# A change to a kernel

A Trainium2 kernel in raw Bass. Each change is traced through the code before it is run; then its result is given, and at the end why.

## The inputs

From the reference program:

~~~python
D_MODEL = 2048
BATCH = 1
SEQ = 256
DEPTH = 1
MIX_WIDTH = D_MODEL
HEAD_DIM = 128
SB_HEADS = 8
SB_WIDTH = SB_HEADS * HEAD_DIM
SB_BLOCK = 128
GLA_HEADS = 4
GLA_HEAD_V = HEAD_DIM
GLA_HEAD_K = HEAD_DIM // 2
GLA_WIDTH = GLA_HEADS * GLA_HEAD_V
GLA_KEY_WIDTH = GLA_HEADS * GLA_HEAD_K
GLA_GATE_RANK = 16
GLA_GATE_TAU = 16.0
GLA_CHUNK = 64
SGU_GROUPS = 4
SGU_WIDTH = MIX_WIDTH - SB_WIDTH - GLA_WIDTH
SGU_GROUP_DIM = SGU_WIDTH // SGU_GROUPS
SGU_CHUNK = 128
N_MIX_HEADS = MIX_WIDTH // HEAD_DIM
N_MEM = 256
XA_HEADS = 4
XA_HEAD_DIM = 128
XA_WIDTH = XA_HEADS * XA_HEAD_DIM
EPS = 1e-6
IN_SPLITS = [SB_WIDTH, SB_WIDTH, SB_WIDTH, SB_WIDTH,
             GLA_KEY_WIDTH, GLA_KEY_WIDTH, GLA_WIDTH, GLA_GATE_RANK, GLA_WIDTH,
             SGU_WIDTH, SGU_WIDTH, SGU_WIDTH]
IN_WIDTH = sum(IN_SPLITS)
IN_OFFSETS = [int(o) for o in np.cumsum(IN_SPLITS)[:-1]]
DEPTH_2 = 2
CHUNK = 64
N_A_LAYERS = DEPTH_2 // 2
N_B_LAYERS = DEPTH_2 - N_A_LAYERS
RWKV_HEAD = 64
def setup_inputs(seed=0):
    out = dict(first_inputs(seed))
    for name, value in second_inputs(seed + 1).items():
        if name != "x":
            out[name + "_2"] = value
    return out
def setup_inputs(seed=0):
    import zlib
    import numpy as np
    out = dict(_drawn_inputs(seed))
    spreads = {}
    factors = {'b_gla_gate': 3.434,
     'sgu_norm': 8.0,
     'b_sgu': 2.91,
     'out_norm': 3.677,
     'norm_xattn': 8.0,
     'norm_mem': 8.0,
     'final_norm_2': 21.704,
     'rwkv_w1_2': 4.114,
     'rwkv_w2_2': 4.175,
     'rwkv_a0_2': 2.694,
     'rwkv_k_k_2': 18.804,
     'rwkv_k_a_2': 4.657,
     'rwkv_lnx_w_2': 4.996,
     'rwkv_lnx_b_2': 4.99,
     'kv_norm_2': 16.824,
     'b_f_2': 4.356,
     'ffn_norm_2': 2.698}
    for name, (base, spread) in spreads.items():
        noise = np.random.default_rng([zlib.crc32(name.encode()), seed]).standard_normal(out[name].shape)
        drawn = base * np.exp(spread * noise) if base else spread * noise
        out[name] = __import__('jax').numpy.asarray(drawn.astype(out[name].dtype))
    for name, factor in factors.items():
        out[name] = (out[name] * factor).astype(out[name].dtype)
    return out
~~~

## The kernel

This version passes the check below. Parts that the changes do not touch are left out, as marked.

~~~python
from contextlib import ExitStack
import concourse.bass as bass
from concourse import mybir
F32 = mybir.dt.float32
F32R = mybir.dt.float32r
U8 = mybir.dt.uint8
ACT = mybir.ActivationFunctionType
ALU = mybir.AluOpType
AXX = mybir.AxisListType.X
P = 128
D = 2048
KT = D // P
S = 256
# ... lines 14 to 19 left out
PHASES = [
# ... lines 21 to 30 left out
PHASES = [p for p in PHASES if p[0] not in ("up0", "mlp0", "mlp1")]
_at = [p[0] for p in PHASES].index("rw_o") + 1
PHASES = PHASES[:_at] + mlp_phases(0) + PHASES[_at:] + mlp_phases(1)
STOPS = {1: "out", 2: "xo", 3: "rw_o", 4: "dn0_3", 5: "fo", 6: "dn1_3"}
def two_block_kernel(nc, a, out, stop=6):
    phases = PHASES[:[p[0] for p in PHASES].index(STOPS[stop]) + 1]
    N0, M0, COUNT, n, m = {}, {}, {}, 0, 0
    for name, count, special in phases:
# ... lines 39 to 42 left out
    with ExitStack() as ctx:
# ... lines 44 to 46 left out
        def at(name, tiles_at, shape, dt=F32):
            return nc.alloc_sbuf_tensor_at(name, shape, dt, offset=BASE + tiles_at * TILE)
        X = at("x_resid", 0, [P, KT, S])
        raw = [at(f"w_raw{i}", 16 + 4 * i, [P, HALF, P]) for i in range(4)]
        wh = [at(f"w_high{i}", 32 + 4 * i, [P, HALF, P], F32R) for i in range(4)]
# ... lines 52 to 57 stand in the diff
        def sb(name, shape, dt=F32):
            return ctx.enter_context(nc.sbuf_tensor(name, shape, dt))
        ident, ones, bones, kge = (sb(x, [P, P]) for x in ("ident", "ones", "bones", "kge"))
# ... lines 61 to 69 left out
        rT, gup = sb("gla_r", [16, S]), sb("gate_up", [16, S])
        w_s = G[:, 8:10, :].rearrange("p a (b n) -> p (a b) n", n=P)
        b_s = G[0:1, 10:12, :].rearrange("p a (b n) -> p (a b) n", n=P)
        bf = sb("b_f_sb", [16, 1])
# ... lines 74 to 77 left out
        ps = [ctx.enter_context(nc.psum_tensor(f"proj{i}", [P, 512], F32)) for i in range(2)]
# ... lines 79 to 81 left out
        def sem(name):
            if name not in names:
                names[name] = ctx.enter_context(nc.semaphore(name))
            return names[name]
# ... lines 86 to 92 left out
        def after(event):
            return sem(POSITION[event][0]), POSITION[event][1]
# ... lines 95 to 112 left out
        def tile(t, k):
            return t[:, bass.ds(k, 1), :].rearrange("p a n -> p (a n)") if not isinstance(k, int) else t[:, k, :]
# ... lines 115 to 130 left out
        for layer in range(2):
# ... lines 132 to 141 left out
        def over(eng, name, body, peel=0, tail=0, between=None):
# ... lines 143 to 163 left out
        def phase_done(eng, name):
            m_end = M0[name] + COUNT[name]
            eng.wait_ge(sem("proj_out0"), (m_end + 1) // 2)
            eng.wait_ge(sem("proj_out1"), m_end // 2)
        def split_next(eng, n, nh, pair, last):
            if last:
                return
            for j in range(2):
                slot = 2 * pair + j
                if eng is nc.scalar:
                    eng.wait_ge(sem("w_used"), n * 2 + j + 1)
                    eng.wait_ge(sem(f"w_loaded{slot}"), nh * 16 + 32)
                    eng.activation(wh[slot][:], raw[slot][:], ACT.Copy).then_inc(sem("w_hi"), 1)
                else:
                    eng.wait_ge(sem("w_hi"), n * 2 + j + 5)
                    eng.tensor_tensor(wl[slot][:], raw[slot][:], wh[slot][:].bitcast(F32), ALU.subtract)\
                       .then_inc(sem("w_lo"), 1)
        last_phase = phases[-1][0]
        def stream(eng, name, evac=None, peel=0):
            def run(tail_only):
                def body(t, n, nh, pair, mh, bank):
                    split_next(eng, n, nh, pair, tail_only and isinstance(n, int) and n >= TOTAL - 2)
                    if evac:
                        evac(t, n, mh, bank)
                return body
            over(eng, name, run(name == last_phase), peel=peel, tail=2 if name == last_phase else 0)
        def project(pe, name, hi, lo, groups=None, between=None):
            def body(t, n, nh, pair, mh, bank):
                if not (isinstance(mh, int) and mh == 0):
                    pe.wait_ge(sem(f"proj_out{bank}"), mh)
                for j in range(2):
                    slot = 2 * pair + j
                    pe.wait_ge(sem("w_lo"), n * 2 + j + 1)
                    for k in range(HALF):
# ... lines 198 to 224 stand in the diff
            "mix": (1, X, 0, "norm_mix", (BH, BL), G, 0),
            "xattn": (2, X, 0, "norm_xattn", (AH, AL), G, 0),
            "final1": (3, X, 0, "final_norm", None, G, 0),
            "rwkv": (4, X, 0, "mix_norm", G, G, 16),
            "ffn0": (5, X, 0, "ffn_norm", (AH, AL), G, 0),
            "kv": (6, X, 0, "kv_norm", (AH, AL), G, 48),
# ... lines 231 to 246 left out
        def before(name, cost):
# ... lines 248 to 250 left out
        def squares_pool(pool, name):
            _, src, k0, gain, dst, scr, s0 = NORMS[name]
            base = 17 * list(SUMMED).index(name)
            acc = scr[:, s0, :]
            def body(t, n, nh, pair, mh, bank):
                sq = scr[:, s0 + 1 + bank, :]
                pool.wait_ge(sem(f"proj_out{bank}"), mh + 1)
                settled(pool)
                if isinstance(t, int) and t == 0:
                    pool.memset(acc, 0.0).then_inc(sem("sum_acc"), 1)
                pool.tensor_tensor(sq, tile(X, t), tile(X, t), ALU.mult).then_inc(sem("sum_sq"), 1)
                pool.wait_ge(sem("sum_acc"), t + (base + 1))
                pool.wait_ge(sem("sum_sq"), t + (base // 17 * 16 + 1))
                settled(pool)
                pool.tensor_tensor(acc, acc, sq, ALU.add).then_inc(sem("sum_acc"), 1)
            over(pool, SUMMED[name], body, peel=2)
        def norm_scalar(act, name):
            _, src, k0, gain, dst, scr, s0 = NORMS[name]
# ... lines 269 to 275 left out
            if sums_of(name):
                act.wait_ge(sem("norm_sum"), before(name, sums_of) + 1)
                act.activation(rstd[:, 0, :], q[0][:, 0:S], ACT.Sqrt, scale=1.0 / D, bias=eps[:, 0:1]).then_inc(sem("norm_std"), 1)
# ... lines 279 to 285 left out
        def norm_tensor(pe, name):
            _, src, k0, gain, dst, scr, s0 = NORMS[name]
            if name in SAME:
                return
            if name in SUMMED:
                pe.wait_ge(sem("sum_acc"), 17 * list(SUMMED).index(name) + 17)
                pe.matmul(q[0][:, 0:S], ones[:], scr[:, s0, :], start=True, stop=True).then_inc(sem("norm_sum"), 1)
                return
            for g in range(4):
                pe.wait_ge(sem("norm_sq"), before(name, squares_of) + g + 1)
                for k in range(4):
                    mm = pe.matmul(q[0][:, 0:S], ones[:], scr[:, s0 + 4 * g + k, :], start=g + k == 0, stop=g + k == 6)
            mm.then_inc(sem("norm_sum"), 1)
        def norm_vector(dve, name):
            _, src, k0, gain, dst, scr, s0 = NORMS[name]
# ... lines 301 to 322 left out
        def norm_ready(name):
            return ("norm_done", lambda g: 4 * NIDX[name] + g + 1)
# ... lines 325 to 328 left out
        SCALE = float(P) ** -0.5
# ... lines 330 to 334 left out
        fscr = G[:, 52:64, :]
# ... lines 336 to 347 left out
                    pool.tensor_copy(b["qS"], tile(G, i * 2 + (c["q0"] + s))).then_inc(sem("att_staged"), 1)
# ... lines 349 to 352 left out
        def att_tensor(pe, name):
# ... lines 354 to 356 left out
            with pe.Fori(0, c["heads"] // 2) as i:
# ... lines 358 to 362 left out
                        mm = pe.matmul(o, b["qS"][:, P * t:P * t + P], tile(G, i * 2 + (c["k0"] + s))[:, 0:W[t]],
                                       start=True, stop=not c["causal"])
# ... lines 365 to 380 left out
                for s in range(2):
# ... lines 382 to 385 left out
                    lo = P if c["causal"] else 0
# ... lines 387 to 407 left out
                    act.activation(tile(c["dst"][0], i * 2 + s), q[4 + s][:, S:2 * S], ACT.Copy).then_inc(sem("att_ohi"), 1)
# ... lines 409 to 419 left out
                            o = dve.scalar_tensor_tensor(out=b["S"][:, S * t:S * t + W[t]], in0=q[s][:, S * t:S * t + W[t]],
                                                         scalar=cT[:, t, bass.ds(i * 2 + s, 1)], in1=cm[:, S - W[t]:S],
                                                         op0=ALU.add, op1=ALU.add)
# ... lines 423 to 441 left out
                    dve.tensor_tensor(tile(c["dst"][1], i * 2 + s), q[4 + s][:, S:2 * S],
                                      tile(c["dst"][0], i * 2 + s).bitcast(F32), ALU.subtract).then_inc(sem("att_out"), 1)
        FB = [att_bufs("fa", s) for s in range(2)]
        HB = ATT["fa"]["hb"]
        FW = (P, S)
        def fused(eng, body, first, steps, after_first=None):
# ... lines 448 to 464 left out
        def fused_pool(pool):
            with pool.Fori(0, 8) as i:
                for s in range(2):
                    pool.wait_ge(sem("att_vt"), i * 2 + (HB + s - 1))
                    settled(pool)
                    pool.tensor_copy(FB[s]["vS"], tile(G, i * 2 + (16 + s))).then_inc(sem("att_staged"), 1)
                    pool.tensor_copy(selS[s], ident[0:16, bass.ds(i * 2 + s, 1)].broadcast_to([16, P]))\
                        .then_inc(sem("att_staged"), 1)
        def fused_tensor(pe, project_chunk, forget):
            v = lambda i, s: i * 2 + (s + 1 + HB)
            def scores(i):
                for s in range(2):
                    b = FB[s]
                    pe.wait_ge(sem("att_staged"), i * 4 + (2 * s + 2 + 2 * HB))
                    bank = (M0["fq"] + s) % 2
                    pe.wait_ge(sem(f"proj_out{bank}"), i + ((M0["fq"] + s) // 2 + 1))
                    for t in range(2):
                        o = q[s][:, S * t:S * t + FW[t]]
                        pe.matmul(o, b["qS"][:, P * t:P * t + P], tile(G, i * 2 + s)[:, 0:FW[t]], start=True, stop=False)
                        mm = pe.matmul(o, selS[s], cneg[:, 0:FW[t]], start=False, stop=True)
                    mm.then_inc(sem("att_score"), 1)
            def turned(i):
                for s in range(2):
                    b = FB[s]
                    pe.wait_ge(sem("att_out"), v(i, s))
                    for t in range(2):
                        mm = pe.transpose(q[4 + s][:, P * t:P * t + P], b["vS"][:, P * t:P * t + P], ident[:])
                    mm.then_inc(sem("att_vt"), 1)
                for s in range(2):
                    b = FB[s]
                    pe.wait_ge(sem("att_prob"), v(i, s))
                    for x, at_ in enumerate((0, S, S + P)):
                        mm = pe.transpose(q[2 + s][:, P * x:P * x + P], b["P"][:, at_:at_ + P], ident[:])
                    mm.then_inc(sem("att_pt"), 1)
            def output(i):
                for s in range(2):
                    b = FB[s]
                    pe.wait_ge(sem("att_ptc"), v(i, s))
                    pe.wait_ge(sem("att_vtc"), v(i, s))
                    pe.matmul(q[4 + s][:, S:2 * S], b["vt"][:, 0:P], b["PT"][:, 0:S], start=True, stop=False)
                    pe.matmul(q[4 + s][:, S + P:2 * S], b["vt"][:, P:2 * P], b["PT"][:, S:S + P], start=False, stop=True)\
                        .then_inc(sem("att_o"), 1)
            fused(pe, project_chunk, scores, (turned, output), forget)
        def fused_scalar(act):
# ... lines 509 to 517 left out
            def turned(i):
                for s in range(2):
                    act.wait_ge(sem("att_pt"), v(i, s))
                    act.activation(FB[s]["PT"][:, 0:3 * P], q[2 + s][:, 0:3 * P], ACT.Copy).then_inc(sem("att_ptc"), 1)
            def output(i):
                for s in range(2):
                    act.wait_ge(sem("att_o"), v(i, s))
                    act.activation(tile(AH, i * 2 + s), q[4 + s][:, S:2 * S], ACT.Copy).then_inc(sem("att_ohi"), 1)
            fused(act, lambda t, n, nh, pair, mh, bank: split_next(act, n, nh, pair, False), exps, (turned, output))
        def fused_vector(dve, ready):
            v = lambda i, s: i * 2 + (s + 1 + HB)
            def chunk(t, n, nh, pair, mh, bank):
# ... lines 530 to 536 stand in the diff
                    dve.wait_ge(sem("att_score"), v(i, s))
                    cm = causal[:, :, :].rearrange("p a n -> p (a n)")
                    for t in range(2):
                        row = cT[:, t, bass.ds(i * 2 + s, 1)] if not isinstance(i, int) else cT[:, t, i * 2 + s:i * 2 + s + 1]
                        o = dve.scalar_tensor_tensor(out=b["S"][:, S * t:S * t + FW[t]], in0=q[s][:, S * t:S * t + FW[t]],
                                                     scalar=row, in1=cm[:, S - FW[t]:S], op0=ALU.add, op1=ALU.add)
# ... lines 543 to 547 left out
                        o = dve.tensor_reduce(stat[:, s, t:t + 1], b["S"][:, S * t:S * t + FW[t]], AXX, ALU.max, negate=True)
# ... lines 549 to 558 left out
            def values(i):
                for s in range(2):
                    dve.wait_ge(sem("att_vt"), v(i, s))
                    dve.tensor_copy(FB[s]["vt"], q[4 + s][:, 0:S]).then_inc(sem("att_vtc"), 1)
            def output(i):
                for s in range(2):
                    dve.wait_ge(sem("att_ohi"), v(i, s))
                    dve.tensor_tensor(tile(AL, i * 2 + s), q[4 + s][:, S:2 * S],
                                      tile(AH, i * 2 + s).bitcast(F32), ALU.subtract).then_inc(sem("att_out"), 1)
            fused(dve, chunk, probs, (values, output), ready)
        class Chain:
            def __init__(self, eng, name):
                self.eng, self.sem, self.n = eng, sem(name), 0
            def after(self, ins):
                self.n += 1
                ins.then_inc(self.sem, 1)
                self.eng.wait_ge(self.sem, self.n)
# ... lines 576 to 702 left out
        def gla_vector(dve, ch):
# ... lines 704 to 748 left out
            dve.wait_ge(*after("gl_o"))
            for x in range(2):
                o = dve.tensor_copy(G[:, 32 + 2 * x:34 + 2 * x, :], q[x][:, :].rearrange("p (a n) -> p a n", a=2))
            o.then_inc(*once("gl_out"))
        def gla_tensor(pe):
            rows_done = Chain(pe, "rows_done")
            keys = project(pe, "xkv", AH, AL, norm_ready("mem"))
            pe.wait_ge(sem("sb_out"), 10)
            for j in range(2):
                mm = pe.matmul(q[0][:, S * j:S * j + S], gup[:, P * j:P * j + P], rT[:, :], start=True, stop=True)
            mm.then_inc(*once("gl_z"))
            for h in range(4):
                for x in range(2):
# ... lines 762 to 764 left out
            for lv, l in enumerate([1, 2, 3, 4, 5, 6, 7, 8, 0], 1):
# ... lines 766 to 770 left out
                kk, qq = (gl_K[l % 2], gl_Q[l % 2]) if l else (G[:, 34:36, :], G[:, 32:34, :])
# ... lines 772 to 792 left out
        def sgu_scalar(act, ch):
            act.wait_ge(*after("gl_out"))
            for h, lo in ((0, 4), (1, 0)):
# ... lines 796 to 798 left out
                act.activation(e, e, ACT.Exp, scale=-GELU).then_inc(sem("sg_exp"), 1)
# ... lines 800 to 802 left out
            act.activation(rstd[:, 0, :], q[0][:, 0:S], ACT.Sqrt, scale=1.0 / 512, bias=eps[:, 0:1]).then_inc(*once("sg_std"))
            act.wait_ge(*after("sg_wt"))
            act.activation(sg_w, bank4(3), ACT.Copy).then_inc(*once("sg_wtc"))
# ... lines 806 to 859 left out
        def mix_scalar(act):
            act.wait_ge(*after("sg_out"))
            for g in range(4):
                act.activation(af(4 * g, 4), G[:, MIX_G[g]:MIX_G[g] + 4, :], ACT.Exp, scale=-1.0).then_inc(sem("mix_e"), 1)
            for g in range(4):
# ... lines 865 to 870 left out
                if g:
                    act.wait_ge(sem("mix_val"), g)
                    act.activation(BH[:, 4 * g - 4:4 * g, :], af(4 * g - 4, 4), ACT.Copy).then_inc(sem("mix_hi"), 1)
            act.wait_ge(sem("mix_val"), 4)
            act.activation(BH[:, 12:16, :], af(12, 4), ACT.Copy).then_inc(sem("mix_hi"), 1)
# ... lines 876 to 884 left out
        def mix_vector(dve, ch):
            def low(g):
                dve.wait_ge(sem("mix_hi"), g + 1)
                dve.tensor_tensor(BL[:, 4 * g:4 * g + 4, :], af(4 * g, 4), BH[:, 4 * g:4 * g + 4, :].bitcast(F32), ALU.subtract)\
                   .then_inc(sem("mix_done"), 1)
# ... lines 890 to 905 left out
        class LoopChain:
            def __init__(self, eng, name, i, per):
                self.eng, self.sem, self.i, self.per, self.k = eng, sem(name), i, per, 0
# ... lines 909 to 912 left out
            def need(self, k):
                self.eng.wait_ge(self.sem, self.i * self.per + k)
            def end(self):
                assert self.k == self.per, self.k
        H, XT = G, G[:, 16:32, :]
        MIXES = {"r": (0, 0, (AH, AL)), "k": (1, 1, (BH, BL)), "v": (2, 2, (AH, AL)), "w": (3, 3, (BH, BL)),
                 "a": (4, 4, (AH, AL)), "g": (5, 5, (BH, BL))}
        def xs_scalar_part(act, mix, t):
            m, c, dst = MIXES[mix]
            if m:
                act.wait_ge(sem("xs_done"), t + (16 * m - 15))
            src = omm[:, bass.ds(t + 16 * c, 1)] if not isinstance(t, int) else omm[:, 16 * c + t:16 * c + t + 1]
            act.activation(tile(XT, t), tile(H, t), ACT.Copy, scale=src).then_inc(sem("xs_here"), 1)
        def xs_scalar_high(act, mix, t):
            m, c, dst = MIXES[mix]
            act.wait_ge(sem("xs_val"), t + (16 * m + 1))
            act.activation(tile(dst[0], t), tile(XT, t), ACT.Copy).then_inc(sem("xs_hi"), 1)
        def xs_vector_add(dve, mix, t):
# ... lines 931 to 933 left out
            dve.scalar_tensor_tensor(out=x[:, 1:S], in0=tile(H, t)[:, 0:S - 1], scalar=col("x_mix", t + 16 * c),
                                     in1=x[:, 1:S], op0=ALU.mult, op1=ALU.add).then_inc(sem("xs_val"), 1)
# ... lines 936 to 945 left out
        def xs_ready(mix):
            return ("xs_done", lambda g: 16 * MIXES[mix][0] + 4 * g + 4)
        SPILL = {"rw_r": 0, "rw_k": 1, "rw_v": 2}
        def spill_before(name, mh, bank):
            m0 = M0["rw_r"]
# ... lines 951 to 966 stand in the diff
        def spill_pool(pool, name):
            def body(t, n, nh, pair, mh, bank):
                pool.wait_ge(sem(f"proj_out{bank}"), mh + 1)
                settled(pool)
                pool.dma_start(spill_ap[SPILL[name], bass.ds(t, 1)].rearrange("a p n -> p (a n)"), G[:, 40 + bank, :])\
                    .then_inc(sem(f"spilled{bank}"), 16)
            over(pool, name, body)
        LORA = {"rw_w1": (0, 96, ACT.Tanh), "rw_a1": (1, 96, ACT.Copy), "rw_g1": (2, P, ACT.Sigmoid)}
        def lora_scalar(act, name):
# ... lines 976 to 989 stand in the diff
            return evac
        def up_tensor(pe):
            n0 = N0["rw_up"]
            for hc in range(12):
                which, part = divmod(hc, 4)
                slot = 2 * ((n0 + hc // 2) % 2) + hc % 2
# ... lines 996 to 999 left out
                kn, parts = ((1, 96), (1, 96), (2, P))[which]
# ... lines 1001 to 1009 left out
                mm.then_inc(sem("w_used"), 1)
        def up_vector(dve):
            n0 = N0["rw_up"]
            for t in range(6):
                split_next(dve, n0 + t, (n0 + t) // 2, (n0 + t) % 2, n0 + t >= TOTAL - 2)
                for j in range(2):
                    hc = 2 * t + j
                    dve.wait_ge(sem("w_used"), 2 * n0 + hc + 1)
# ... lines 1018 to 1069 left out
        def turns(eng, start, turn, finish=None):
# ... lines 1071 to 1078 left out
        def rw_pool(pool):
# ... lines 1080 to 1084 left out
            def load(j, par):
                for s in range(2):
                    pool.wait_ge(sem("rw_bon"), j * 2 + (s + 1))
                    settled(pool)
                    pair = bass.ds(j * 2 + s, 1) if not isinstance(j, int) else slice(j * 2 + s, j * 2 + s + 1)
# ... lines 1090 to 1092 left out
            def load_values(j, par):
                for s in range(2):
                    pool.wait_ge(sem("rw_out"), j * 2 + (s + 1))
                    settled(pool)
                    pair = bass.ds(j * 2 + s, 1) if not isinstance(j, int) else slice(j * 2 + s, j * 2 + s + 1)
# ... lines 1098 to 1211 left out
        def rw_tensor(pe):
# ... lines 1213 to 1223 left out
            def turn(i, par, j, last):
                v = lambda s: i * 2 + (s + 1)
                halves = LoopChain(pe, "rw_rows", i, 6)
# ... lines 1227 to 1241 left out
                    pairs(s, (3 * s, "at", "bt"), (3 * s + 1, "bt", "at"), (3 * s + 2, "kt", "at")).then_inc(sem("rw_m1"), 1)
# ... lines 1243 to 1344 left out
        def rw_vector(dve):
# ... lines 1346 to 1365 left out
                        dve.tensor_scalar(t["kk"], t["in"][:, 1, :], col("k_k", self.j * 2 + s), None, ALU.mult).then_inc(sem("rw_kk0"), 1)
# ... lines 1367 to 1387 left out
                    self.k = two(self.ch, lambda s, t: dve.tensor_tensor(t["kk"], t["kk"], t["sq"], ALU.mult), k)
# ... lines 1389 to 1393 left out
                        self.ch.do(dve.scalar_tensor_tensor(out=st[s]["at"], in0=RW_T[s]["kk"], scalar=-1.0, in1=RW_T[s]["ex"][:, 2, :],
                                                            op0=ALU.mult, op1=ALU.mult))
# ... lines 1396 to 1421 left out
            def turn(i, par, j, last):
                v = lambda s: i * 2 + (s + 1)
                fin = Finish(last, 1 - par) if last is not None else None
                nxt = Ahead(j, 1 - par) if j is not None else None
# ... lines 1426 to 1474 left out
            class Finish:
# ... lines 1476 to 1486 left out
                def scale(self):
# ... lines 1488 to 1506 left out
            def finish(i, par):
                f = Finish(i, par)
                f.centre()
                f.scale()
                f.gate()
                f.low()
# ... lines 1513 to 1531 stand in the diff
        block = ctx.enter_context(nc.Block())
        done2 = stop >= 2
# ... lines 1534 to 1541 left out
        def _(sp):
            sp.dma_start(mtok, a["mem"][0].rearrange("(b p) d -> p b d", p=P)).then_inc(sem("mem_in"), 16)
            sp.dma_start(xtok, a["x"][0].rearrange("(b p) d -> p b d", p=P)).then_inc(sem("x_in"), 16)
            for name, _c, special in phases:
                def body(t, n, nh, pair, mh, bank):
                    for j in range(2):
                        slot = 2 * pair + j
                        if not (isinstance(n, int) and n < 2):
                            sp.wait_ge(sem("w_lo"), n * 2 + (j - 3))
                        src, kind = SRC[name](t, j)
                        flat = raw[slot][:, :, :].rearrange("p k n -> p (k n)")
                        if kind == "xo":
                            dst = flat.rearrange("p (k n) -> p k n", k=4)
                        elif kind == "up96":
                            dst = flat[0:96, 0:512]
                        elif kind == "up256":
                            dst = flat.rearrange("p (k n) -> p k n", k=2)
                        else:
                            dst = raw[slot][:, :, 0:kind]
                        sp.dma_start(dst, src).then_inc(sem(f"w_loaded{slot}"), 16)
# ... lines 1562 to 1642 left out
        def _(act):
# ... lines 1644 to 1700 left out
            for layer, lim in ((0, 4), (1, 6)):
                if layer == 1 and stop >= 5:
# ... lines 1703 to 1709 left out
                    act.activation(fscr[0:16, 6, :], fscr[0:16, 6, :], ACT.Ln, bias=1.0).then_inc(*once("f_ln"))
# ... lines 1711 to 1720 left out
            for u in range(1, 8, 2):
                act.wait_ge(sem("fin_t"), u + 1)
                act.activation(otok[:, u // 4, 512 * (u % 4):512 * (u % 4) + 512], q[u % 4][:, :], ACT.Copy).then_inc(sem("fin_a"), 1)
        @block.vector
        def _(dve):
# ... lines 1726 to 1744 left out
            dve.tensor_scalar(neg[:, 32:48], pc("k_a", 16), -1.0, 1.0, ALU.mult, ALU.add).then_inc(*once("prm2"))
            for h in range(4):
                dve.wait_ge(sem("w_hi"), h + 1)
                dve.tensor_tensor(wl[h][:], raw[h][:], wh[h][:].bitcast(F32), ALU.subtract).then_inc(sem("w_lo"), 1)
            norm_vector(dve, "mix")
            norm_vector(dve, "mem")
# ... lines 1751 to 1763 stand in the diff
                att_vector(dve, "xa")
                for t in range(4):
                    n = N0["xo"] + t
                    split_next(dve, n, n // 2, n % 2, n >= TOTAL - 2)
                    for j in range(2):
                        hc = 2 * t + j
                        dve.wait_ge(sem("w_used"), 2 * n + j + 1)
                        x = X[:, 2 * hc:2 * hc + 2, :]
                        dve.tensor_tensor(x, q[hc % 2][:, :].rearrange("p (a n) -> p a n", a=2), x, ALU.add).then_inc(sem("xo_out"), 1)
            if stop >= 3:
                norm_vector(dve, "final1")
# ... lines 1775 to 1781 stand in the diff
                xs_bulk(dve, "g", xs_vector_add, xs_vector_low)
                stream(dve, "rw_g1", lora_vector(dve, "rw_g1"))
                up_vector(dve)
# ... lines 1785 to 1791 stand in the diff
                    norm_vector(dve, "fox")
                    stream(dve, "fk", out_copy(dve, G, 0))
# ... lines 1794 to 1801 stand in the diff
                    ch.after(dve.tensor_tensor(fscr[0:16, 7, :], fscr[0:16, 7, :], fscr[0:16, 6, :], ALU.add))
                    ch.after(dve.tensor_tensor_scan(cneg, ones[0:16, 0:1].broadcast_to([16, S]), fscr[0:16, 7, :], 0.0, ALU.mult, ALU.add))
                    dve.tensor_scalar(cpos, cneg, -1.0, None, ALU.mult).then_inc(*once("f_c"))
                    def turned():
                        dve.wait_ge(*after("f_t"))
# ... lines 1807 to 1818 stand in the diff
                dve.tensor_copy(otok[:, u // 4, 512 * (u % 4):512 * (u % 4) + 512], q[u % 4][:, :]).then_inc(sem("fin_d"), 1)
        @block.tensor
        def _(pe):
# ... lines 1822 to 1831 left out
            pe.wait_ge(sem("prow_in"), 16 * len(rows))
            for x in range(NROW):
                mm = pe.transpose(q[4][:, P * x:P * x + P], prow[:, x, :], ident[:])
            mm.then_inc(*once("prm_t"))
            norm_tensor(pe, "mix")
            project(pe, "in_a", BH, BL, norm_ready("mix"), lambda: norm_tensor(pe, "mem"))
            for name in ("in_r", "in_b"):
                project(pe, name, BH, BL, norm_ready("mix"))
            pe.wait_ge(sem("small_in"), 32)
            sb_tensor(pe)
            gla_tensor(pe)
            sgu_tensor(pe)
            mix_tensor(pe)
            project(pe, "out", BH, BL, ("mix_done", lambda g: g + 1))
            if stop >= 2:
                norm_tensor(pe, "xattn")
                project(pe, "xq", AH, AL, norm_ready("xattn"))
                phase_done(pe, "xq")
                att_tensor(pe, "xa")
                pe.wait_ge(sem("att_out"), 6)
                for hc in range(8):
                    n = N0["xo"] + hc // 2
                    slot = 2 * (n % 2) + hc % 2
# ... lines 1855 to 1857 left out
                    for o in range(2):
                        dst = q[hc % 2][:, S * o:S * o + S]
                        for k in range(4):
# ... lines 1861 to 1863 left out
                            mm = pe.matmul(dst, l_, BH[:, k, :], start=False, stop=k == 3)
                    mm.then_inc(sem("w_used"), 1)
                pe.wait_ge(sem("xo_out"), 8)
            if stop >= 3:
                norm_tensor(pe, "final1")
                norm_tensor(pe, "rwkv")
                for name, mix in (("rw_r", "r"), ("rw_k", "k"), ("rw_v", "v"), ("rw_w1", "w"), ("rw_a1", "a"), ("rw_g1", "g")):
                    d = MIXES[mix][2]
                    project(pe, name, d[0], d[1], xs_ready(mix))
                up_tensor(pe)
                pe.wait_ge(sem("up_out"), 12)
                rw_tensor(pe)
                pe.wait_ge(sem("rw_out"), 20)
                project(pe, "rw_o", AH, AL)
            for layer, lim in ((0, 4), (1, 6)):
                if layer == 1 and stop >= 5:
                    norm_tensor(pe, "kv")
                    norm_tensor(pe, "fox")
                    for name in ("fk", "fv", "ff"):
                        project(pe, name, AH, AL, norm_ready("kv"))
                    def forget():
                        pe.wait_ge(*after("f_c"))
                        for b in range(2):
                            mm = pe.transpose(q[0][:, 16 * b:16 * b + 16], cpos[:, P * b:P * b + P], ident[0:16, 0:16])
                        mm.then_inc(*once("f_t"))
                        pe.wait_ge(*after("f_ready"))
                    fused_tensor(pe, project(pe, "fq", BH, BL, norm_ready("fox")), forget)
                    pe.wait_ge(sem("att_out"), 22)
                    project(pe, "fo", AH, AL)
                if stop >= lim:
                    norm_tensor(pe, f"ffn{layer}")
                    for up, dn, idx in mlp(layer):
                        project(pe, up, AH, AL, norm_ready(f"ffn{layer}"))
                        project(pe, dn, BH, BL, ("hid_done", lambda g, idx=idx: idx + 4 * g + 4))
            norm_tensor(pe, "final2")
            norm_all(pe, "final2")
            for u in range(8):
                if u > 3:
                    pe.wait_ge(sem("fin_a" if u % 2 else "fin_d"), (u - 4) // 2 + 1)
                for x in range(4):
                    mm = pe.transpose(q[u % 4][:, P * x:P * x + P], X[:, 4 * (u % 4) + x, P * (u // 4):P * (u // 4) + P], ident[:])
# ... lines 1905 to 1922 left out
~~~

## The check

Each version is built for the chip and then run in the instruction-level simulator with its race detector on. The run must end, and the outputs must be finite and agree with the reference within bounds. A version can fail by a data race, a semaphore race, a deadlock, NaN or inf, wrong values, a read of memory that it has not written, or a refusal by the build. The simulator fills memory that was never written with NaN and refuses most reads of bytes that still belong to an earlier tile.

## Change 1, to the kernel above

~~~diff
--- before.py
+++ after.py
@@ -52,6 +52,7 @@
         wl = [at(f"w_low{i}", 48 + 4 * i, [P, HALF, P], F32R) for i in range(4)]
         AH, AL = at("a_high", 64, [P, KT, S], F32R), at("a_low", 80, [P, KT, S], F32R)
         BH, BL = at("b_high", 96, [P, KT, S], F32R), at("b_low", 112, [P, KT, S], F32R)
+        PAIR = {AH.name: at("a_both", 64, [P, 2, KT, S], F32R), BH.name: at("b_both", 96, [P, 2, KT, S], F32R)}
         AF, BF = at("a_scratch", 64, [P, 32, S]), at("b_scratch", 96, [P, 32, S])
         G = at("g", 128, [P, 64, S])
         LH, LL = at("lora_high", 184, [P, 4, S], F32R), at("lora_low", 188, [P, 4, S], F32R)
@@ -198,27 +199,39 @@
                         kk = HALF * j + k
                         if groups and kk % 4 == 0:
                             pe.wait_ge(sem(groups[0]), groups[1](kk // 4))
-                        o = ps[bank][:, 0:S]
-                        pe.matmul(o, wh[slot][:, k, :], hi[:, kk, :], start=kk == 0, stop=False)
-                        pe.matmul(o, wh[slot][:, k, :], lo[:, kk, :], start=False, stop=False)
-                        mm = pe.matmul(o, wl[slot][:, k, :], hi[:, kk, :], start=False, stop=kk == KT - 1)
+                        both = PAIR[hi.name][:, :, kk, :]
+                        pe.matmul(ps[bank][:, :].rearrange("p (a n) -> p a n", a=2), wh[slot][:, k, :], both,
+                                  start=kk == 0, stop=False)
+                        mm = pe.matmul(ps[bank][:, 0:S], wl[slot][:, k, :], hi[:, kk, :], start=False, stop=kk == KT - 1)
                     mm.then_inc(sem("w_used"), 1)
             if name in ("fq", "xkv"):
                 return body
             over(pe, name, body, peel=2 if M0[name] == 0 else 0, between=between)
+        def both_halves(dve, dst, bank, parts=P):
+            return dve.tensor_reduce(dst, ps[bank][0:parts, :].rearrange("p (a n) -> p n a", a=2), AXX, ALU.add)
+        HALF0, halves = {}, 0
+        for name, count, special in phases:
+            if name in ("out", "xq", "rw_o", "fq", "fo") or name[:2] == "dn":
+                HALF0[name] = halves
+                halves += count
         def out_copy(eng, dst, k0, scale=None):
             def evac(t, n, mh, bank):
                 eng.wait_ge(sem("w_used"), n * 2 + 2)
                 if scale:
-                    o = eng.tensor_scalar(tile(dst, k0 + t), ps[bank][:, 0:S], scale, None, ALU.mult)
+                    eng.tensor_scalar(tile(dst, k0 + t), ps[bank][:, 0:S], scale, None, ALU.mult).then_inc(sem("half_out"), 1)
+                    eng.wait_ge(sem("half_out"), t + (HALF0["xq"] + 1))
+                    o = eng.scalar_tensor_tensor(out=tile(dst, k0 + t), in0=ps[bank][:, S:2 * S], scalar=scale,
+                                                 in1=tile(dst, k0 + t), op0=ALU.mult, op1=ALU.add)
                 else:
-                    o = eng.tensor_copy(tile(dst, k0 + t), ps[bank][:, 0:S])
+                    o = both_halves(eng, tile(dst, k0 + t), bank)
                 o.then_inc(sem(f"proj_out{bank}"), 1)
             return evac
-        def out_resid(eng):
+        def out_resid(eng, name):
             def evac(t, n, mh, bank):
                 eng.wait_ge(sem("w_used"), n * 2 + 2)
-                eng.tensor_tensor(tile(X, t), ps[bank][:, 0:S], tile(X, t), ALU.add).then_inc(sem(f"proj_out{bank}"), 1)
+                eng.tensor_tensor(tile(X, t), ps[bank][:, 0:S], tile(X, t), ALU.add).then_inc(sem("half_out"), 1)
+                eng.wait_ge(sem("half_out"), t + (HALF0[name] + 1))
+                eng.tensor_tensor(tile(X, t), ps[bank][:, S:2 * S], tile(X, t), ALU.add).then_inc(sem(f"proj_out{bank}"), 1)
             return evac
         NORMS = {
             "mem": (0, G, 32, "norm_mem", (AH, AL), G, 16),
@@ -530,7 +543,10 @@
                 split_next(dve, n, nh, pair, False)
                 dve.wait_ge(sem("w_used"), n * 2 + 2)
                 s = (bank - M0["fq"]) % 2
-                dve.tensor_scalar(FB[s]["qS"], ps[bank][:, 0:S], SCALE, None, ALU.mult).then_inc(sem(f"proj_out{bank}"), 1)
+                dve.tensor_scalar(FB[s]["qS"], ps[bank][:, 0:S], SCALE, None, ALU.mult).then_inc(sem("half_out"), 1)
+                dve.wait_ge(sem("half_out"), t + (HALF0["fq"] + 1))
+                dve.scalar_tensor_tensor(out=FB[s]["qS"], in0=ps[bank][:, S:2 * S], scalar=SCALE, in1=FB[s]["qS"],
+                                         op0=ALU.mult, op1=ALU.add).then_inc(sem(f"proj_out{bank}"), 1)
             def probs(i):
                 for s in range(2):
                     b = FB[s]
@@ -951,16 +967,16 @@
             return mh - (m0 // 2 if m0 % 2 == bank else (m0 + 1) // 2)
         def spill_scalar(act, name, nxt):
             def evac(t, n, mh, bank):
-                act.wait_ge(sem("w_used"), n * 2 + 2)
-                before = spill_before(name, mh, bank)
-                if not (isinstance(before, int) and before == 0):
-                    act.wait_ge(sem(f"spilled{bank}"), before * 16)
-                act.activation(G[:, 40 + bank, :], ps[bank][:, 0:S], ACT.Copy).then_inc(sem(f"proj_out{bank}"), 1)
                 xs_scalar_part(act, nxt, t)
                 xs_scalar_high(act, nxt, t)
             return evac
-        def spill_vector(dve, nxt):
+        def spill_vector(dve, name, nxt):
             def evac(t, n, mh, bank):
+                dve.wait_ge(sem("w_used"), n * 2 + 2)
+                before = spill_before(name, mh, bank)
+                if not (isinstance(before, int) and before == 0):
+                    dve.wait_ge(sem(f"spilled{bank}"), before * 16)
+                both_halves(dve, G[:, 40 + bank, :], bank).then_inc(sem(f"proj_out{bank}"), 1)
                 xs_vector_add(dve, nxt, t)
                 xs_vector_low(dve, nxt, t)
             return evac
@@ -976,14 +992,17 @@
             k0, parts, func = LORA[name]
             def evac(t, n, mh, bank):
                 f = G[0:parts, 36 + k0 + t, :]
-                act.wait_ge(sem("w_used"), n * 2 + 2)
-                act.activation(f, ps[bank][0:parts, 0:S], func).then_inc(sem(f"proj_out{bank}"), 1)
                 act.wait_ge(sem(f"proj_out{bank}"), mh + 1)
+                act.activation(f, f, func).then_inc(sem("lora_f"), 1)
+                act.wait_ge(sem("lora_f"), k0 + t + 1)
                 act.activation(LH[0:parts, k0 + t, :], f, ACT.Copy).then_inc(sem("lora_hi"), 1)
             return evac
         def lora_vector(dve, name):
             k0, parts, func = LORA[name]
             def evac(t, n, mh, bank):
+                dve.wait_ge(sem("w_used"), n * 2 + 2)
+                both_halves(dve, G[0:parts, 36 + k0 + t, :], bank, parts)\
+                   .then_inc(sem(f"proj_out{bank}"), 1)
                 dve.wait_ge(sem("lora_hi"), k0 + t + 1)
                 dve.tensor_tensor(LL[0:parts, k0 + t, :], G[0:parts, 36 + k0 + t, :], LH[0:parts, k0 + t, :].bitcast(F32), ALU.subtract)\
                    .then_inc(sem("lora_done"), 1)
@@ -1513,19 +1532,17 @@
             turns(dve, start, turn, finish)
         def relu_scalar(act, idx):
             def evac(t, n, mh, bank):
-                r, sqr = G[:, 16 + bank, :], G[:, 18 + bank, :]
-                act.wait_ge(sem("w_used"), n * 2 + 2)
-                if not (isinstance(t, int) and t < 2 and idx == 0):
-                    act.wait_ge(sem("hid_done"), t + (idx - 1))
-                act.activation(r, ps[bank][:, 0:S], ACT.Relu).then_inc(sem(f"proj_out{bank}"), 1)
+                sqr = G[:, 18 + bank, :]
                 act.wait_ge(sem("hid_sq"), t + (idx + 1))
                 act.activation(tile(BH, t), sqr, ACT.Copy).then_inc(sem("hid_hi"), 1)
             return evac
         def relu_vector(dve, idx):
             def evac(t, n, mh, bank):
                 r, sqr = G[:, 16 + bank, :], G[:, 18 + bank, :]
+                dve.wait_ge(sem("w_used"), n * 2 + 2)
+                both_halves(dve, r, bank).then_inc(sem(f"proj_out{bank}"), 1)
                 dve.wait_ge(sem(f"proj_out{bank}"), mh + 1)
-                dve.tensor_tensor(sqr, r, r, ALU.mult).then_inc(sem("hid_sq"), 1)
+                dve.scalar_tensor_tensor(out=sqr, in0=r, scalar=0.0, in1=r, op0=ALU.max, op1=ALU.mult).then_inc(sem("hid_sq"), 1)
                 dve.wait_ge(sem("hid_hi"), t + (idx + 1))
                 dve.tensor_tensor(tile(BL, t), sqr, tile(BH, t).bitcast(F32), ALU.subtract).then_inc(sem("hid_done"), 1)
             return evac
@@ -1751,13 +1768,13 @@
             stream(dve, "in_a", out_copy(dve, G, 0), peel=2)
             stream(dve, "in_r", lambda t, n, mh, bank: (
                 dve.wait_ge(sem("w_used"), n * 2 + 2),
-                dve.tensor_copy(rT[:], ps[bank][0:16, 0:S]).then_inc(sem(f"proj_out{bank}"), 1)))
+                both_halves(dve, rT[:], bank, 16).then_inc(sem(f"proj_out{bank}"), 1)))
             stream(dve, "in_b", out_copy(dve, G, 40))
             sb_vector(dve)
             gla_vector(dve, ch)
             sgu_vector(dve, ch)
             mix_vector(dve, ch)
-            stream(dve, "out", out_resid(dve))
+            stream(dve, "out", out_resid(dve, "out"))
             if stop >= 2:
                 norm_vector(dve, "xattn")
                 stream(dve, "xq", out_copy(dve, G, 16, SCALE))
@@ -1775,7 +1792,7 @@
                 norm_vector(dve, "rwkv")
                 xs_bulk(dve, "r", xs_vector_add, xs_vector_low)
                 for name, nxt in (("rw_r", "k"), ("rw_k", "v"), ("rw_v", "w")):
-                    stream(dve, name, spill_vector(dve, nxt))
+                    stream(dve, name, spill_vector(dve, name, nxt), peel=2 if name == "rw_r" else 0)
                 stream(dve, "rw_w1", lora_vector(dve, "rw_w1"))
                 xs_bulk(dve, "a", xs_vector_add, xs_vector_low)
                 stream(dve, "rw_a1", lora_vector(dve, "rw_a1"))
@@ -1785,7 +1802,7 @@
                 for b in range(2):
                     dve.wait_ge(sem(f"up_spilled{b}"), 16 * 6)
                 rw_vector(dve)
-                stream(dve, "rw_o", out_resid(dve))
+                stream(dve, "rw_o", out_resid(dve, "rw_o"))
             for layer, lim in ((0, 4), (1, 6)):
                 if layer == 1 and stop >= 5:
                     norm_vector(dve, "kv")
@@ -1794,8 +1811,9 @@
                     stream(dve, "fv", out_copy(dve, G, 16))
                     stream(dve, "ff", lambda t, n, mh, bank: (
                         dve.wait_ge(sem("w_used"), n * 2 + 2),
-                        dve.tensor_scalar(fscr[0:16, 5, :], ps[bank][0:16, 0:S], bf[:, 0:1], None, ALU.add).then_inc(sem(f"proj_out{bank}"), 1)))
+                        both_halves(dve, fscr[0:16, 8, :], bank, 16).then_inc(sem(f"proj_out{bank}"), 1)))
                     phase_done(dve, "ff")
+                    ch.after(dve.tensor_scalar(fscr[0:16, 5, :], fscr[0:16, 8, :], bf[:, 0:1], None, ALU.add))
                     ch.after(dve.tensor_scalar(fscr[0:16, 7, :], fscr[0:16, 5, :], -1.0, 0.0, ALU.mult, ALU.max))
                     dve.tensor_copy(fscr[0:16, 8, :], fscr[0:16, 7, :]).then_inc(*once("f_in"))
                     dve.wait_ge(*after("f_ln"))
@@ -1807,12 +1825,12 @@
                         dve.tensor_copy(fscr[:, 2, 0:32], q[0][:, 0:32]).then_inc(*once("f_ready"))
                         dve.wait_ge(*after("f_ready"))
                     fused_vector(dve, turned)
-                    stream(dve, "fo", out_resid(dve))
+                    stream(dve, "fo", out_resid(dve, "fo"))
                 if stop >= lim:
                     norm_vector(dve, f"ffn{layer}")
                     for up, dn, idx in mlp(layer):
                         stream(dve, up, relu_vector(dve, idx))
-                        stream(dve, dn, out_resid(dve))
+                        stream(dve, dn, out_resid(dve, dn))
             norm_vector(dve, "final2")
             for u in range(0, 8, 2):
                 dve.wait_ge(sem("fin_t"), u + 1)
~~~

### Trace

1. The diff, in order.
 - `PAIR` adds `a_both` (tiles 64 to 95) and `b_both` (96 to 127) over AH/AL and BH/BL.
 - `project`: one wh matmul over both halves into all 512 columns of `ps[bank]`, then wl x hi onto columns 0:S.
 - `both_halves`, `HALF0`, `out_copy`, `out_resid`: evacuation sums the two halves; new semaphore `half_out`.
 - fused `chunk`: qS is written in two operations.
 - spill: evacuation of `G[:, 40+bank]` moves from act to dve; rw_r gains `peel=2` on dve.
 - lora: dve sums into `G[0:parts, 36+k0+t]`, act applies func in place; new semaphore `lora_f`.
 - relu: dve sums into `G[:, 16+bank]` and forms the squared relu; act's waits and Relu go.
 - in_r, ff and the `out_resid` calls follow; ff stages through fscr 8.

2. Does `PAIR` name the right bytes? AH starts at tile 64 and is KT*S = 16 tiles long; AL starts at 80. `a_both[:, 0, kk, :]` is tile 64+kk and `[:, 1, kk, :]` is tile 80+kk. For B these are 96+kk and 112+kk. Every printed `project` call passes AH,AL or BH,BL, and both keys come from `.name` of those handles. The bytes are written through AH, AL, BH, BL; AF and BF already overlay the same addresses. The lo half was previously read by the next matmul of the same kk, after the same `groups` wait, so no read moves ahead of its producer.

3. Is the matmul legal, and does it accumulate correctly? The moving operand is [P, 2, 256], 512 columns; the output is 512 fp32, one 2 KiB bank. The Trainium skill's PSUM page states that `first_mm` clears bits over the whole bank in the written quadrants and overwrites. At kk=0 the wide matmul therefore writes all 512 columns and sets their bits. The narrow matmul then adds to 0:S. kk=1..15 add to both. Columns 0:S end as wh·hi + wl·hi and S:2S as wh·lo; their sum is the old three-term result.

4. Columns S:2S never receive `stop=True`. Is that a fault? The same page says `last_mm` has no observable effect. The fused output's kept code also closes a group over columns S+P:2S only, after opening S:2S.

5. Can PE overwrite a bank still being read? PE waits `proj_out{bank}` >= mh. In every two-operation evacuation the increment sits on the second operation, and the first carries only `half_out`. Both reads precede the release. DVE waits `w_used` >= n*2+2, the last matmul of the chunk, before reading.

6. `both_halves`: the input is [P, 256, 2] with steps 1 and 256, reduced over X, giving [P, 256] into a 2-D fp32 SBUF tile. One PSUM input, fp32 throughout. For rT and fscr the partitions are 0:16 on both sides, for lora 0:96 or 0:128. No rule given is broken.

7. `half_out` values. Only dve increments and waits it. For "out", HALF0 is 0: t=0 increments to 1 and waits 1; t=7 waits 8; t=15 waits 16. "xq" has HALF0 16: t=0 takes it to 17 and waits 17. Then rw_o, fq, fo and the dn phases follow in phase order. Each chunk's second operation thus sees the first one's write. The scaled second form has in0 in PSUM, in1 in SBUF and an immediate scalar: legal.

8. fq uses `t + (HALF0["fq"] + 1)`, where `chunk` ignored t before. The call sits inside `fused`, left out; the signature is `body(t, n, nh, pair, mh, bank)`, and nothing printed shows another t. The qS write keeps its old waits, and PE reads qS only after `proj_out`.

9. Spill, removed waits on act: `w_used`, `spilled`. Does act now write AH for "v" while PE still reads it for rw_r? `stream` runs `split_next(act, ...)` first, and its j=1 trip waits `w_used` >= n*2+2, exactly the removed value. PE matmuls complete in program order, so all rw_r reads are finished. The `spilled` wait moved with the write to dve.

10. Spill values: with peel=2, t=0 and 1 are integers, `before` is 0 and the wait is skipped. At t=2 `before` is 1 and the wait is 16, met by the bank's first DMA. At t=15 bank 0 needs 7*16. Pool issues each DMA after `proj_out` mh+1, now raised by dve. Deadlock question: dve needs act's `w_hi`, which needs only `w_used` and the load; act's `xs_val` comes from dve after the sum. That sum needs only PE and earlier spills. No cycle. With integer t, `xs_vector_add` uses `tile`, which handles it, and `col`, whose body is left out.

11. Lora: dve sums into f and raises `proj_out`; act waits mh+1, writes f in place, waits `lora_f` at k0+t+1. The values run 1 (w1), 2 (a1), 3 and 4 (g1), with one increment each. LH is written after that, and dve reads f after `lora_hi`. Tiles 36..39 do not meet spill tiles 40, 41.

12. Relu: (max(r,0))*r equals the old square. RAW on r is closed by `proj_out` mh+1. Act's removed `hid_done` wait protected r and sqr at t-2. Is r at t=2 overwritten while t=0's read runs? dve waited `hid_hi` for t=0, which follows act's read of sqr, which follows the multiply that read r. For sqr, dve's own subtract at t=0 precedes the sum at t=1, whose `proj_out` increment dve awaits; VectorE is strict FIFO. Act's write of BH is still gated by `split_next`'s `w_used`.

13. ff: fscr 8 receives the sum, `phase_done` waits for it, and `ch.after` waits for the bias add into fscr 5 before the next read. fscr 8 is rewritten only after the chained read finished, still before `f_in`.

14. The xkv evacuation lies in left-out lines; those would have to go through `out_copy`, and the printed lines do not show it. Two semaphores are added; SBUF does not grow, since PAIR overlays.

15. Weighing: no printed line yields a race, a cycle or a wrong sum. The riskiest new access is dve's rewriting of r and sqr without act's `hid_done` gate, closed by `dve.wait_ge(sem("hid_hi"), t + (idx + 1))`. Remaining doubt lies in unseen xkv and `fused` lines and in the builder's view of the overlay. The forecast is a pass.

Verdict before the run: it passes the check (chance of passing: 78 in 100).

### Result

The version read memory that it had not written, or went out of bounds.

~~~text
RuntimeError: Attempt to read data for sbuf tensor b_both_67 (id: 25) accessed memory that's potentially conflicting with
  - b_high_64 (line 48, 
~~~

## Trying a fix

The message says that a read through `b_both` touched bytes the simulator holds as possibly conflicting with `b_high`, the handle allocated by `at`; `(line 48,` fits the line of that helper's `alloc_sbuf_tensor_at`, and the rest is cut. The id 25 and suffixes 67 and 64 are allocation labels. BH is tiles 96 to 111 and BL 112 to 127, both written through their own handles, while `both = PAIR[hi.name][:, :, kk, :]` reads tiles 96+kk and 112+kk through a third handle that nobody ever writes. Right addresses are therefore not enough: step 2 treated the overlay as harmless because of AF and BF. The first such read is likely in `in_a`. The added `PAIR` line set it off. For this read the bytes must be written and read under one handle. `a_both` has the same slip, so both pairs become the allocation, with high and low as views of it; that also spares any copy.

~~~diff
--- before.py
+++ after.py
@@ -51,7 +51,7 @@
         wh = [at(f"w_high{i}", 32 + 4 * i, [P, HALF, P], F32R) for i in range(4)]
         wl = [at(f"w_low{i}", 48 + 4 * i, [P, HALF, P], F32R) for i in range(4)]
-        AH, AL = at("a_high", 64, [P, KT, S], F32R), at("a_low", 80, [P, KT, S], F32R)
-        BH, BL = at("b_high", 96, [P, KT, S], F32R), at("b_low", 112, [P, KT, S], F32R)
-        PAIR = {AH.name: at("a_both", 64, [P, 2, KT, S], F32R), BH.name: at("b_both", 96, [P, 2, KT, S], F32R)}
+        A2, B2 = at("a_both", 64, [P, 2, KT, S], F32R), at("b_both", 96, [P, 2, KT, S], F32R)
+        AH, AL = A2[:, 0, :, :], A2[:, 1, :, :]
+        BH, BL = B2[:, 0, :, :], B2[:, 1, :, :]
         AF, BF = at("a_scratch", 64, [P, 32, S]), at("b_scratch", 96, [P, 32, S])
         G = at("g", 128, [P, 64, S])
@@ -200,5 +200,5 @@
                         if groups and kk % 4 == 0:
                             pe.wait_ge(sem(groups[0]), groups[1](kk // 4))
-                        both = PAIR[hi.name][:, :, kk, :]
+                        both = (A2 if hi is AH else B2)[:, :, kk, :]
                         pe.matmul(ps[bank][:, :].rearrange("p (a n) -> p a n", a=2), wh[slot][:, k, :], both,
                                   start=kk == 0, stop=False)
~~~

Writers of AH, AL, BH and BL now mark bytes of `a_both` or `b_both`, the handles that the wide matmul reads. Tile addresses, semaphores and space stay as they were. `XT = G[:, 16:32, :]` already shows such a view indexed by `tile`. The new risk is a left-out use that needs a tensor handle instead of a view. Beyond the first read, the unseen `xkv` evacuation and the split evacuations are still untested by a run, which keeps the forecast moderate. Chance of passing: 73 in 100.

The patched version passed the check.

The run confirms that addressing both halves through `A2` and `B2` satisfies this simulator; addresses, values and waits are the same, so the patch quiets the check and gives up nothing of the change. It was not run on a chip. No run tested the `A2` half alone. No other printed place needs mending.

## Why change 1 failed

The deciding rule comes from the check's text, which refuses "most reads of bytes that still belong to an earlier tile", and from the runs: here ownership follows the tensor handle rather than the address. Before the change, `project` read `hi[:, kk, :]` and `lo[:, kk, :]` through the handles that had written them. By the code, a chip would read the same bytes under either name; only the checker objects.

The trace in hindsight. Step 2 is the error. It noted that "The bytes are written through AH, AL, BH, BL; AF and BF already overlay the same addresses" and took equal addresses for enough. It had the decisive fact, a reader whose handle no printed line writes, and did not set it against the check's printed rule.

The AF/BF overlay is no precedent: in the printed mix lines `af(4 * g, 4)`, whose definition is left out, is written by the Exp activation before it is read under that name. Listing the printed writers of `b_both` would have given an empty list before the run.

Step 15 then ranked the relu buffers as the riskiest access, though the `PAIR` read was riskier.

Step 12 also rests sqr's reuse on "VectorE is strict FIFO" together with the wait on the next chunk's `proj_out`. The Trainium skill's VectorE page lets an instruction that is not held start before earlier ones have finished, so the wait on a later instruction is an inference about the earlier one, not a printed rule. It is not the fault reported here, and the patched version leaves those lines as they are.

To carry over. When a change adds a second `alloc_sbuf_tensor_at` handle over live bytes, find for each read which handle last wrote the bytes. If it was another overlapping handle, as here, expect this simulator to refuse the read although the address is right; views of one tensor avoid that.
